# A change to a kernel

A Trainium2 kernel in raw Bass. Each change is traced through the code before it is run; then its result is given, and at the end why.

## The inputs

From the reference program:

~~~python
D_MODEL = 2048
BATCH = 1
SEQ = 256
DEPTH = 1
HEAD_DIM = 64
N_HEADS_SWA = 16
N_KV_SWA = 2
N_HEADS_FOX = 16
WINDOW = 128
BLOCK = 128
D_FF = 5632
CONV_WIDTH = 3
EPS = 1e-6
D_SWA = N_HEADS_SWA * HEAD_DIM
D_KV_SWA = N_KV_SWA * HEAD_DIM
D_FOX = N_HEADS_FOX * HEAD_DIM
D_MIX = D_SWA + D_FOX
D_IN = D_SWA + 2 * D_KV_SWA + 3 * D_FOX + N_HEADS_FOX
MIX_WIDTH = D_MODEL
HEAD_DIM_2 = 128
SB_HEADS = 8
SB_WIDTH = SB_HEADS * HEAD_DIM_2
SB_BLOCK = 128
GLA_HEADS = 4
GLA_HEAD_V = HEAD_DIM_2
GLA_HEAD_K = HEAD_DIM_2 // 2
GLA_WIDTH = GLA_HEADS * GLA_HEAD_V
GLA_KEY_WIDTH = GLA_HEADS * GLA_HEAD_K
GLA_GATE_RANK = 16
GLA_GATE_TAU = 16.0
GLA_CHUNK = 64
SGU_GROUPS = 4
SGU_WIDTH = MIX_WIDTH - SB_WIDTH - GLA_WIDTH
SGU_GROUP_DIM = SGU_WIDTH // SGU_GROUPS
SGU_CHUNK = 128
N_MIX_HEADS = MIX_WIDTH // HEAD_DIM_2
N_MEM = 256
XA_HEADS = 4
XA_HEAD_DIM = 128
XA_WIDTH = XA_HEADS * XA_HEAD_DIM
IN_WIDTH = sum(IN_SPLITS)
_drawn_inputs = setup_inputs
def setup_inputs(seed=0):
    out = dict(first_inputs(seed))
    for name, value in second_inputs(seed + 1).items():
        if name != "x":
            out[name + "_2"] = value
    return out
def setup_inputs(seed=0):
    import zlib
    import numpy as np
    out = dict(_drawn_inputs(seed))
    spreads = {}
    factors = {'conv_b': 3.208,
     'norm_mix_2': 5.144,
     'b_gla_gate_2': 7.893,
     'sgu_norm_2': 8.0,
     'b_sgu_2': 6.186,
     'out_norm_2': 8.0,
     'norm_xattn_2': 8.0,
     'norm_mem_2': 8.0,
     'final_norm_2': 2.76}
    for name, (base, spread) in spreads.items():
        noise = np.random.default_rng([zlib.crc32(name.encode()), seed]).standard_normal(out[name].shape)
        drawn = base * np.exp(spread * noise) if base else spread * noise
        out[name] = __import__('jax').numpy.asarray(drawn.astype(out[name].dtype))
    for name, factor in factors.items():
        out[name] = (out[name] * factor).astype(out[name].dtype)
    return out
~~~

## The kernel

This version passes the check below. Parts that the changes do not touch are left out, as marked.

~~~python
from contextlib import ExitStack
import concourse.bass as bass
from concourse import mybir
F32 = mybir.dt.float32
F32R = mybir.dt.float32r
BF16 = mybir.dt.bfloat16
I32 = mybir.dt.int32
ALU = mybir.AluOpType
ACT = mybir.ActivationFunctionType
AX = mybir.AxisListType.X
P = 128
S = 256
# ... lines 13 to 21 left out
D_FF = 5632
FFT = D_FF // P
# ... lines 24 to 34 left out
W = 512
PIECE = 1024
SLOTS = 4
PLAN = (
    [("kv_a", 4), ("q_a", 8), ("q_a", 8), ("v_b", 8), ("v_b", 8), ("q_b", 8), ("k_b", 8), ("q_b", 8), ("k_b", 8)]
    + [("w_out", 8)] * 4 + [("w_up", 8)] * 22 + [("w_down", 24)] * 4
    + [("gla_qk", 8), ("gla_v", 8)] + [("sb_q", 8)] * 2 + [("sb_k", 8)] * 2 + [("sb_v", 8)] * 2
    + [("gla_g", 8), ("sgu_u", 8), ("sgu_v", 8), ("sgu_g", 8)] + [("sb_g", 8)] * 2
    + [("xk", 8), ("xv", 8)] + [("w_out2", 8)] * 4 + [("xq", 8)] + [("xo", 2)] * 4
)
FIRST_PIECE = [sum(n for _, n in PLAN[:g]) for g in range(len(PLAN) + 1)]
GROUP = {}
for _g, (_name, _n) in enumerate(PLAN):
# ... lines 48 to 53 stand in the diff
GAIN_ROWS = BSGU_AT + SGU_GROUPS
PHASES = ["pre_mix", "grp", "pre_ffn", "norm_mix_2", "norm_mem_2", "out_norm_2", "norm_xattn_2"]
READER = [GROUP[n][0] for n in ("kv_a", "w_out", "w_up", "gla_qk", "xk", "w_out2", "xq")]
# ... lines 57 to 59 left out
def build(nc, A, out):
    with ExitStack() as ctx:
        def sem(name):
            return ctx.enter_context(nc.semaphore(name))
        def region(specs):
            with ExitStack() as scope:
                return [scope.enter_context(nc.sbuf_tensor(n, shape, dt)) for n, shape, dt in specs]
        def keep(name, shape, dt=F32):
# ... lines 68 to 86 stand in the diff
        (work, mix_gain, qaT, kaT, ka2, va, qbT, kbT, vb, eye2, eye_f, distm, foxm, probs, probsT, biased, sink, sink8,
         bf, fz, fm, fa, lf2, c8, cT2, gain_rows, conv_rows, junk, junk_d) = region([
             ("work", [P, NB, D], F32), ("mix_gain", [P, D], F32), ("qaT", [P, 8, S], F32), ("kaT", [P, S], F32),
# ... lines 90 to 94 left out
             ("cT2", [P, S], F32R), ("gain_rows", [GAIN_ROWS, P], F32), ("conv_rows", [2 * FFT, 4, P], F32),
             ("junk", [P, 2048], BF16), ("junk_d", [P, 2048], BF16)])
        g_hi, g_lo, cv_gate, cv_val, coef = region([
            ("g_hi", [P, FFT, S], F32R), ("g_lo", [P, FFT, S], F32R), ("cv_gate", [P, 4, S], F32),
            ("cv_val", [P, 4, S], F32), ("coef", [P, 2, 4, 4], F32)])
        with ExitStack() as scope:
# ... lines 101 to 103 left out
            with ExitStack() as inner:
                def part(name, shape, dt=F32):
                    return inner.enter_context(nc.sbuf_tensor(name, shape, dt))
                gqk = part("gqk", [P, 2, 2, S])
                gvv = part("gvv", [P, NB, 512])
                la = part("la", [P, NB, S])
                bT = part("bT", [P, 2, S])
# ... lines 111 to 131 left out
            sb_one = loc("sb_one", [P, P])
            tri_neg = loc("tri_neg", [P, P])
            ones_neg = loc("ones_neg", [P, P])
# ... lines 135 to 147 stand in the diff
                def part(name, shape, dt=F32):
                    return inner.enter_context(nc.sbuf_tensor(name, shape, dt))
                z_s = part("z_s", [P, 2, 384])
                z_m = part("z_m", [P, 2, 384])
                z_e = part("z_e", [P, 2, 384])
                z_p = part("z_p", [P, 2, 384])
                z_a = part("z_a", [P, 2, 384])
            with ExitStack() as inner:
                def part(name, shape, dt=F32):
                    return inner.enter_context(nc.sbuf_tensor(name, shape, dt))
                out_gain = part("out_gain", [P, D])
                junk2 = part("junk2", [P, 2048], BF16)
                junk2_d = part("junk2_d", [P, 2048], BF16)
        bank = [ctx.enter_context(nc.psum_tensor(f"bank{i}", [P, 512], F32)) for i in range(4)]
        upper = ctx.enter_context(nc.psum_tensor("upper", [P, 4, 512], F32))
        bank += [upper[:, i, :] for i in range(4)]
        raw_loaded = [sem(f"raw_loaded{i}") for i in range(SLOTS)]
        hi_ready, lo_ready, mm_done = sem("hi_ready"), sem("lo_ready"), sem("mm_done")
        banks_free = sem("banks_free")
        x_loaded = [sem("x_loaded0"), sem("x_loaded1")]
        rows_loaded, consts_loaded = sem("rows_loaded"), sem("consts_loaded")
        conv_loaded, conv_T, conv_ready = sem("conv_loaded"), sem("conv_T"), sem("conv_ready")
        fr_loaded, fr_split_hi, fr_split_lo, fr_done = sem("fr_loaded"), sem("fr_split_hi"), sem("fr_split_lo"), sem("fr_done")
        ident_ready, pool_ready, dve_ready = sem("ident_ready"), sem("pool_ready"), sem("dve_ready")
        rows_T, tables_ready, first_row = sem("rows_T"), sem("tables_ready"), sem("first_row")
# ... lines 173 to 179 stand in the diff
        scores_done, biased_done, row_max, neg_max, exp_done, den_done, recip_done, probs_T, probsT_copied, pv_done, out_done = [
            sem(n) for n in ("scores_done", "biased_done", "row_max", "neg_max", "exp_done", "den_done", "recip_done",
                             "probs_T", "probsT_copied", "pv_done", "out_done")]
        gain_loaded, y_scaled, x_added = sem("gain_loaded"), sem("y_scaled"), sem("x_added")
        sq_first, mul_first, sums_ready = sem("sq_first"), sem("mul_first"), sem("sums_ready")
# ... lines 185 to 190 stand in the diff
            sem(n) for n in ("cleared", "rel_ready", "decayed", "qk_decayed", "level_scores", "level_added", "gla_out", "gla_copied")]
        z_done, zs_done, zabs_done, zexp_done, zln_done, zmask_done, zmax_done, sp_done, spm_done, inc_done, t_done, a_done, so_done, so_copied = [
            sem(n) for n in ("z_done", "zs_done", "zabs_done", "zexp_done", "zln_done", "zmask_done", "zmax_done", "sp_done",
                             "spm_done", "inc_done", "t_done", "a_done", "so_done", "so_copied")]
        sgu_sq, sgu_mean, sgu_root, sgu_rstd, sgu_vn, sguT_done, sguT_ready, sgu_mixed, sgu_done = [
            sem(n) for n in ("sgu_sq", "sgu_mean", "sgu_root", "sgu_rstd", "sgu_vn", "sguT_done", "sguT_ready", "sgu_mixed", "sgu_done")]
        mem_loaded, hsq_done, hsum_done, hmean, hroot, hrstd, hscaled, hgated = [
            sem(n) for n in ("mem_loaded", "hsq_done", "hsum_done", "hmean", "hroot", "hrstd", "hscaled", "hgated")]
        xs_done, xmax_done, xneg_done, xexp_done, xrecip_done, xnorm_done, xpT_done, xpT_copied, xo_done, xo_hi, xo_lo = [
            sem(n) for n in ("xs_done", "xmax_done", "xneg_done", "xexp_done", "xrecip_done", "xnorm_done", "xpT_done",
                             "xpT_copied", "xo_done", "xo_hi", "xo_lo")]
        out_scaled0, out_scaled, stored, x_gained = sem("out_scaled0"), sem("out_scaled"), sem("stored"), sem("x_gained")
        def st(k, n=2):
# ... lines 204 to 211 stand in the diff
            return 2 * (g + 1) + off
        def piece_size(u):
            g = max(i for i in range(len(PLAN)) if FIRST_PIECE[i] <= u)
            return P * 4 if PLAN[g][0] == "w_down" and u - FIRST_PIECE[g] >= 20 else PIECE
        block = ctx.enter_context(nc.Block())
        @block.sync
        def _(sp):
            def load(src, row, kcs, col, w, u, i=None, step=0):
                s = u % SLOTS
                if u >= SLOTS:
                    sp.wait_ge(lo_ready, u - SLOTS + 1 + (0 if i is None else i * step))
                rows = src[row:row + kcs * P]
                cols = rows[:, col:col + w] if i is None or isinstance(col, int) else rows[:, bass.ds(col, w)]
                sp.dma_start(wide(raw, s, kcs, w), cols.rearrange("(k p) n -> p k n", p=P)).then_inc(raw_loaded[s], 16)
            def group(src, col, g, i=None, step=0, pieces=(2,) * 8, w=W):
                row = 0
                for j, kcs in enumerate(pieces):
                    load(src, row, kcs, col, w, FIRST_PIECE[g] + j, i, step)
                    row += kcs * P
            w_in = A["w_in"][0]
            xr = A["x"][0].rearrange("(b p) d -> b p d", p=P)
# ... lines 233 to 236 left out
            def gain(name, lo, n, src):
                r = GAIN_AT[name] + lo
                sp.dma_start(gain_rows[r:r + n, :], src[0].rearrange("(k p) -> k p", p=P)).then_inc(rows_loaded, 16)
            gain("grp", 0, 8, A["grp_swa_g"])
            gain("grp", 8, 8, A["grp_fox_g"])
            gain("pre_ffn", 0, 16, A["pre_ffn_g"])
            gain("norm_mix_2", 0, 16, A["norm_mix_2"])
            gain("out_norm_2", 0, 16, A["out_norm_2"])
            gain("norm_mem_2", 0, 16, A["norm_mem_2"])
            gain("norm_xattn_2", 0, 16, A["norm_xattn_2"])
            sp.dma_start(gain_rows[BSGU_AT:BSGU_AT + SGU_GROUPS, :], A["b_sgu_2"][0]).then_inc(rows_loaded, 16)
            for g, col in enumerate([QA, QA + W, VB, VB + W, QB, KB, QB + W, KB + W], 1):
                group(w_in, col, g)
            with sp.Fori(0, 2) as i:
                for e in range(2):
                    group(A["w_out"][0], i * (2 * W) + e * W, GROUP["w_out"][e], i, 16)
            with sp.Fori(0, 11) as i:
                for e in range(2):
                    group(A["w_up"][0], i * W + e * D_FF, GROUP["w_up"][e], i, 16)
            with sp.Fori(0, 2) as i:
                for e in range(2):
                    group(A["w_down"][0], i * (2 * W) + e * W, GROUP["w_down"][e], i, 48, pieces=DOWN)
            w_in2 = A["w_in_2"][0]
            sp.wait_ge(fr_split_lo, 1)
            sp.dma_start(fr_raw[:, :, :], w_in2[:, GLR:GLR + 16].rearrange("(k p) n -> p k n", p=P)).then_inc(fr_loaded, 16)
            group(w_in2, GLQ, GROUP["gla_qk"][0])
# ... lines 263 to 276 left out
            with sp.Fori(0, 2) as i:
                for e in range(2):
                    group(A["w_out_2"][0], i * (2 * W) + e * W, GROUP["w_out2"][e], i, 16)
            group(A["w_xq_2"][0], 0, GROUP["xq"][0])
            for e in range(4):
                group(A["w_xo_2"][0], e * W, GROUP["xo"][e], pieces=(2, 2))
# ... lines 283 to 290 left out
        def _(pool):
# ... lines 292 to 304 left out
            pool.dma_start(conv_rows[:, 0:3, :], A["conv_w"][0].rearrange("c (t p) -> t c p", p=P)).then_inc(conv_loaded, 16)
            pool.dma_start(conv_rows[:, 3, :], A["conv_b"][0].rearrange("(t p) -> t p", p=P)).then_inc(conv_loaded, 16)
            pool.dma_start(sink[:, :], A["sinks"][0].partition_broadcast(P)).then_inc(consts_loaded, 16)
            pool.dma_start(bf[:, :], A["b_forget"][0].rearrange("(h a) -> h a", a=1)).then_inc(consts_loaded, 16)
# ... lines 309 to 326 left out
                for half in range(2):
                    pool.dma_start(ka2[half * HD:(half + 1) * HD, kv, half, :], kaT[kv * HD:(kv + 1) * HD, :]).then_inc(k_copied, 16)
            pool.dma_start(mix_gain[:, :], A["post_mix_g"][0].partition_broadcast(P)).then_inc(gain_loaded, 16)
# ... lines 330 to 339 stand in the diff
            pool.memset(sb_one[:, :], 1.0).then_inc(second_pool, 1)
            pool.memset(tri_neg[:, :], -1.0).then_inc(second_pool, 1)
            pool.memset(ones_neg[:, :], -1.0).then_inc(second_pool, 1)
# ... lines 343 to 350 left out
            pool.dma_start(out_gain[:, :], A["final_norm_2"].partition_broadcast(P)).then_inc(gain_loaded, 16)
        @block.scalar
        def _(act):
            def split(u, i=None, step=0, n=None):
                if u >= TOTAL:
                    return
                s = u % SLOTS
                n = n or piece_size(u)
# ... lines 359 to 365 stand in the diff
                    split(u + j + SLOTS - 1, i, step)
                    if side and j:
                        side(j - 1)
                if side and not take:
                    side(n - 1)
                act.wait_ge(mm_done, FIRST_PIECE[g + 1] + (0 if i is None else i * step))
                if take:
                    take()
                if side and take:
                    side(n - 1)
            def out_of(g, b):
                return bank[2 * (g % 2) + b][:, :]
            def copy_out(dst, g, b=0, func=ACT.Copy):
                act.activation(dst, out_of(g, b), func).then_inc(banks_free, 1)
            def warm(k, func):
                act.wait_ge(dve_ready, 1)
                act.activation(stat[:, 240 + k:241 + k], ones[:, 0:1], func)
            def phase(n, side=None):
                at = GAIN_AT[PHASES[n]]
                if n == 0:
                    act.wait_ge(tables_ready, 1)
                for c in range(KC):
                    if side and c % 4 == 0 and c // 4 < SLOTS - 1:
# ... lines 389 to 391 left out
                    ins = act.activation(hT_hi[:, c, :], bank[pair_bank(n, c // 2)][:, c % 2 * S:(c % 2 + 1) * S], ACT.Copy,
                                         scale=gains[:, at + c:at + c + 1])
                    if c % 2:
                        ins.then_inc(hiT_done, 1)
            def scale_part(dst, src, n, factor):
                act.wait_ge(rstd_ready, n)
                for b in range(NB):
                    act.activation(dst[:, b, 3 * W:D], src[:, b, 3 * W:D], ACT.Copy, scale=factor(b, 3)).then_inc(scaled_act, 1)
            n_squares = [0]
            def square(src, col, done, jk):
                if done is squares:
# ... lines 403 to 409 left out
            act.dma_start(gain_rows[0:KC, :], A["pre_mix_g"][0].rearrange("(k p) -> k p", p=P)).then_inc(first_row, 16)
# ... lines 411 to 419 left out
            act.activation(fr_hi[:, :, :], fr_raw[:, :, :], ACT.Copy).then_inc(fr_split_hi, 1)
            def probs_copy(i):
# ... lines 422 to 424 left out
                act.activation(probsT[:, i % 2, :], bank[6][:, 0:384], ACT.Copy).then_inc(probsT_copied, 1)
# ... lines 426 to 461 left out
            act.activation(kaT[:, :], bank[0][:, 0:S], ACT.Copy).then_inc(banks_free, 1)
# ... lines 463 to 474 left out
            def k_halves(g, pair):
                act.wait_ge(k_cleared, 2)
                act.activation(kbT[0:HD, pair:pair + 2, 0, :], out_of(g, 0)[0:HD, :].rearrange("p (a b) -> p a b", a=2), ACT.Copy)
                act.activation(kbT[HD:P, pair:pair + 2, 1, :], out_of(g, 0)[HD:P, :].rearrange("p (a b) -> p a b", a=2),
                               ACT.Copy).then_inc(banks_free, 1)
# ... lines 480 to 488 left out
            def squares_out(g, i, jk, n):
                m = i * 2 + n % 4
                act.activation(jk[:, 0:W], out_of(g, 0), ACT.Square, accum_out=part_sq[:, 0, bass.ds(m, 1)]).then_inc(sq_first, 1)
                act.wait_ge(mul_first, n + 1 + i * 2)
                act.activation(jk[:, W:2 * W], out_of(g, 1), ACT.Square, accum_out=part_sq[:, 1, bass.ds(m, 1)]).then_inc(banks_free, 1)
# ... lines 494 to 511 left out
            def taps(e, i):
                g = GROUP["w_up"][e]
# ... lines 514 to 519 left out
            def glu_hi(i):
                act.wait_ge(glu_done, i + 1)
                act.activation(g_hi[:, bass.ds(i * 4, 4), :], cv_val[:, :, :], ACT.Copy).then_inc(g_hi_done, 1)
            def up(i, last=None):
                group(GROUP["w_up"][0], i, 16, side=lambda j: glu_hi(last) if j == 2 and last is not None else None)
                taps(0, i)
                def gelu(j):
                    if j == 1:
                        act.wait_ge(banks_free, evacuated(GROUP["w_up"][0]) + i * 4)
                        act.activation(cv_gate[:, :, :], cv_gate[:, :, :], ACT.Gelu_apprx_tanh).then_inc(gelu_done, 1)
                group(GROUP["w_up"][1], i, 16, side=gelu)
                act.wait_ge(g_lo_done, i) if last is not None else None
                taps(1, i)
            up(0)
            with act.Fori(1, 11) as i:
# ... lines 535 to 537 left out
            for i in range(2):
                for e in range(2):
                    g = GROUP["w_down"][e]
# ... lines 541 to 549 left out
            act.activation(fr_hi[:, :, :], fr_raw[:, :, :], ACT.Copy).then_inc(fr_split_hi, 1)
            phase(3)
            g = GROUP["gla_qk"][0]
            group(g)
# ... lines 554 to 560 stand in the diff
                act.wait_ge(gate_logits, 1)
                act.activation(la[:, :, :].rearrange("p a b -> p (a b)"), bank[5][:, :], ACT.Abs).then_inc(ga_abs, 1)
                act.wait_ge(ga_abs, 1)
# ... lines 564 to 566 left out
            def decay_sums():
                act.wait_ge(cum_done, 1)
                act.activation(bT[:, :, :].rearrange("p a b -> p (a b)"), bank[6][:, :], ACT.Copy, scale=1.0 / GATE_TAU).then_inc(b_ready, 1)
# ... lines 570 to 578 left out
            def gla_side(n):
# ... lines 580 to 585 left out
                if n == 22:
                    act.wait_ge(gla_out, 2)
                    act.activation(mix2[:, 0, 1024:1536], bank[6][:, :], ACT.Copy).then_inc(gla_copied, 1)
            dsts = [(sbq, 0), (sbq, 4), (sbk, 0), (sbk, 4)]
            for n in range(6):
                g = GROUP["sb_q"][0] + n
# ... lines 592 to 594 left out
                else:
                    copy_out(sbv[:, 0, W * (n - 4):W * (n - 3)], g)
            def stick(i):
                if i < SB_HEADS:
# ... lines 599 to 603 left out
                    act.activation(z_s[:, s, :], bank[4][:, 0:384], ACT.Copy, scale=WIDE_SCALE).then_inc(zs_done, 1)
# ... lines 605 to 668 left out
            g = GROUP["xq"][0]
            group(g, take=lambda: copy_out(mix2[:, 0, 0:W], g))
# ... lines 671 to 676 left out
            def x_probs(h):
# ... lines 678 to 680 left out
                act.activation(x_pT[:, h % 2, :], bank[4 + h][:, :], ACT.Copy).then_inc(xpT_copied, 1)
            def x_out_hi(h):
                act.wait_ge(xo_done, h + 1)
                act.activation(hT_hi[:, h, :], bank[4 + h][:, 0:S], ACT.Copy).then_inc(xo_hi, 1)
# ... lines 685 to 697 left out
            for e in range(4):
                g = GROUP["xo"][e]
                group(g)
                for b in range(NB):
                    act.wait_ge(banks_free, evacuated(g) - 1 + b)
                    act.activation(junk2[:, b * W:(b + 1) * W], x_tok[:, b, e * W:(e + 1) * W], ACT.Square,
# ... lines 704 to 708 left out
            for c in range(2):
                act.activation(mem_tok[:, 0, c * D // 2:(c + 1) * D // 2], x_tok[:, 0, c * D // 2:(c + 1) * D // 2], ACT.Copy,
                               scale=st(16)[:, 0:1]).then_inc(out_scaled0, 1)
        @block.vector
        def _(dve):
            def split(u, i=None, step=0, n=None):
                if u >= TOTAL:
                    return
# ... lines 717 to 723 stand in the diff
                    split(u + j + SLOTS - 1, i, step)
                    if side and j:
                        side(j - 1)
                if side and not take:
                    side(n - 1)
                dve.wait_ge(mm_done, FIRST_PIECE[g + 1] + (0 if i is None else i * step))
                if take:
                    take()
                if side and take:
                    side(n - 1)
# ... lines 734 to 737 left out
            def phase(n, side=None):
                at = GAIN_AT[PHASES[n]]
                for c in range(KC):
                    if side and c % 4 == 0 and c // 4 < SLOTS - 1:
# ... lines 742 to 744 left out
                    dve.scalar_tensor_tensor(out=hT_lo[:, c, :], in0=bank[pair_bank(n, c // 2)][:, c % 2 * S:(c % 2 + 1) * S],
                                             scalar=gains[:, at + c:at + c + 1], in1=hT_hi[:, c, :].bitcast(F32),
                                             op0=ALU.mult, op1=ALU.subtract).then_inc(loT_done, 1)
# ... lines 748 to 755 left out
            def square1(src, col, n, jk):
                dve.tensor_tensor_reduce(jk, src, src, 1.0, 0.0, ALU.mult, ALU.add, col).then_inc(squares_d, 1)
                dve.wait_ge(squares_d, n)
            def scale_rows(dst, src, factor):
                for c in range(3):
                    for b in range(NB):
                        dve.tensor_scalar(dst[:, b, c * W:(c + 1) * W], src[:, b, c * W:(c + 1) * W], factor(b, c), None,
                                          ALU.mult).then_inc(scaled, 1)
            n_sums = [0]
            def total_squares(k, n=4):
                dve.tensor_reduce(st(k), part_sq[:, :, 0:n], AX, ALU.add).then_inc(sums_ready, 1)
# ... lines 767 to 773 stand in the diff
            dve.wait_ge(x_loaded[1], 16)
            square1(x_tok[:, 1, 0:D // 2], part_sq[:, 1, 0:1], 1, junk_d[:, 0:D // 2])
            dve.wait_ge(squares, 2)
# ... lines 777 to 785 left out
            dve.tensor_tensor(fr_lo[:, :, :], fr_raw[:, :, :], fr_hi[:, :, :].bitcast(F32), ALU.subtract).then_inc(fr_split_lo, 1)
            def bias(i):
# ... lines 788 to 796 left out
                else:
                    for b, (lo, hi) in enumerate(((0, 128), (128, 384))):
                        dve.scalar_tensor_tensor(out=biased[:, s, lo:hi], in0=bank[4 + s][:, lo:hi], scalar=c8[:, b, h:h + 1],
                                                 in1=foxm[:, lo:hi], op0=ALU.add, op1=ALU.add).then_inc(biased_done, 1)
# ... lines 801 to 835 left out
            dve.tensor_scalar(sink8[:, :], sink[:, :], HD ** 0.5, None, ALU.mult).then_inc(dve_ready, 1)
            dve.tensor_copy(eye2[:, :], eye_f[:, :]).then_inc(dve_ready, 1)
# ... lines 838 to 845 left out
            dve.tensor_tensor(fa[:, :], fm[:, :], fa[:, :], ALU.subtract).then_inc(f_log, 1)
            for g in (1, 2):
                group(g)
                copy_out(qaT[:, 4 * (g - 1) + 2:4 * g, :].rearrange("p a b -> p (a b)"), g)
                if g == 1:
# ... lines 851 to 858 left out
                    dve.tensor_copy(conv[:, :, :].rearrange("p a b -> p (a b)"), bank[4][:, 0:4 * 2 * FFT]).then_inc(conv_ready, 1)
                    dve.tensor_copy(gains[:, KC:GAIN_ROWS], bank[4][:, 4 * 2 * FFT + KC:4 * 2 * FFT + GAIN_ROWS]).then_inc(tables_ready, 1)
                else:
# ... lines 862 to 865 left out
                    dve.scalar_tensor_tensor(out=cT2[32:48, :], in0=bank[7][32:48, 0:S], scalar=-HD ** 0.5,
                                             in1=cT2[32:48, :].bitcast(F32), op0=ALU.mult, op1=ALU.subtract).then_inc(f_c, 1)
# ... lines 868 to 930 left out
            def glu(i):
                dve.wait_ge(gelu_done, i + 1)
                dve.wait_ge(banks_free, evacuated(GROUP["w_up"][1]) + i * 4)
                dve.tensor_tensor(cv_val[:, :, :], cv_gate[:, :, :], cv_val[:, :, :], ALU.mult).then_inc(glu_done, 1)
            def glu_lo(i):
                dve.wait_ge(g_hi_done, i + 1)
                dve.tensor_tensor(g_lo[:, bass.ds(i * 4, 4), :], cv_val[:, :, :], g_hi[:, bass.ds(i * 4, 4), :].bitcast(F32),
                                  ALU.subtract).then_inc(g_lo_done, 1)
            def up(i, last=None):
                if last is not None:
                    dve.wait_ge(banks_free, evacuated(GROUP["w_up"][1]) + last * 4)
# ... lines 942 to 973 left out
            dve.tensor_tensor(fr_lo[:, :, :], fr_raw[:, :, :], fr_hi[:, :, :].bitcast(F32), ALU.subtract).then_inc(fr_split_lo, 1)
# ... lines 975 to 998 left out
            def gate_logs():
                dve.wait_ge(ga_ln, 1)
                dve.scalar_tensor_tensor(out=la[:, :, :].rearrange("p a b -> p (a b)"), in0=bank[5][:, :], scalar=0.0,
                                         in1=la[:, :, :].rearrange("p a b -> p (a b)"), op0=ALU.min, op1=ALU.subtract).then_inc(ga_log, 1)
# ... lines 1003 to 1005 left out
            def level(n):
# ... lines 1007 to 1018 left out
                dve.tensor_tensor(halves(decay[:, 1, :], 0), ref, bv[:, :, 0:half], ALU.subtract).then_inc(rel_ready, 1)
                dve.wait_ge(decayed, n + 1)
                if n == 0:
                    dve.wait_ge(banks_free, evacuated(GROUP["gla_qk"][0]))
# ... lines 1023 to 1027 left out
            def collect(n):
# ... lines 1029 to 1033 left out
                if n == 0:
                    dve.tensor_copy(heads(inter[:, :]), pairs(0)).then_inc(level_added, 2)
# ... lines 1036 to 1088 left out
            def sgu_norm():
# ... lines 1090 to 1095 left out
                dve.wait_ge(second_loaded, 64)
# ... lines 1097 to 1195 left out
            def x_out_lo(h):
                dve.wait_ge(xo_hi, h + 1)
                dve.tensor_tensor(hT_lo[:, h, :], bank[4 + h][:, 0:S], hT_hi[:, h, :].bitcast(F32), ALU.subtract).then_inc(xo_lo, 1)
# ... lines 1199 to 1210 left out
            for e in range(4):
                g = GROUP["xo"][e]
                group(g)
                onto_x(g, None, 0, e * W)
                dve.wait_ge(gain_loaded, 48)
                for b in range(NB):
# ... lines 1217 to 1220 left out
                    dve.tensor_tensor(x_tok[:, b, e * W:(e + 1) * W], x_tok[:, b, e * W:(e + 1) * W], out_gain[:, e * W:(e + 1) * W],
# ... lines 1222 to 1230 left out
        def _(pe):
            def three(o, l_hi, l_lo, r_hi, r_lo, start, stop):
                pe.matmul(o, l_hi, r_hi, start=start, stop=False, skip_group_check=True)
                pe.matmul(o, l_hi, r_lo, start=False, stop=False, skip_group_check=True)
                return pe.matmul(o, l_lo, r_hi, start=False, stop=stop, skip_group_check=True)
            def group(g, mode, i=None, step=0, kcs=(2,) * 8, a_hi=hT_hi, a_lo=hT_lo, first=None, chunks=False, heads=False, side=None):
                u = FIRST_PIECE[g]
                pair = 2 * (g % 2)
                if g >= 2:
                    pe.wait_ge(banks_free, 2 * (g - 1) + (0 if i is None else i * (4 if step else 0)))
                k = 0
                total = sum(kcs)
# ... lines 1243 to 1249 stand in the diff
                        if heads:
                            pe.wait_ge(xo_lo, k + 1)
                        if chunks:
                            pe.wait_ge(g_lo_done, 10 + (k >= 40))
                        if mode == "tok":
                            for b in range(NB):
                                ins = three(bank[pair + b][:, :], a_hi[:, k, b * P:(b + 1) * P], a_lo[:, k, b * P:(b + 1) * P],
                                            hi[:, c, :], lo[:, c, :], k == 0, k == total - 1)
                        else:
                            for ft in range(4):
                                o = bank[pair + ft // 2][:, ft % 2 * S:(ft % 2 + 1) * S]
                                ins = three(o, hi[:, c, ft * P:(ft + 1) * P], lo[:, c, ft * P:(ft + 1) * P],
                                            a_hi[:, k, :], a_lo[:, k, :], k == 0 and ft % 2 == 0, k == total - 1)
                        k += 1
                    ins.then_inc(mm_done, 1)
                    if side:
                        side(j)
            def phase(n, src, done, done_act=None):
                g = READER[n]
                for q in range(KC // 2):
                    if q == 0 or done_act and q in (2, 4):
                        pe.wait_ge(scaled, done + 2 * (q // 2) + 2)
                    if done_act and q == 6:
                        pe.wait_ge(scaled_act, done_act)
# ... lines 1274 to 1279 left out
                            ins = pe.transpose(bank[pair_bank(n, q)][:, c % 2 * S + b * P:c % 2 * S + (b + 1) * P],
                                               src[:, b, c * P:(c + 1) * P], ident[:, :])
                    ins.then_inc(tr_done, 1)
# ... lines 1283 to 1289 stand in the diff
            pe.wait_ge(tables_ready, 1)
            stay_warm(7, 48)
            phase(0, work, 0, 2)
            for j in range(4):
                pe.wait_ge(lo_ready, j + 1)
                hi, lo = wide(w_hi, j, 4, 256), wide(w_lo, j, 4, 256)
                for c in range(4):
                    k = 4 * j + c
                    pe.wait_ge(loT_done, max(k + 1, 4))
                    for m in range(2):
                        ins = three(bank[m][:, 0:S], hi[:, c, m * P:(m + 1) * P], lo[:, c, m * P:(m + 1) * P],
                                    hT_hi[:, k, :], hT_lo[:, k, :], k == 0, k == KC - 1)
                ins.then_inc(mm_done, 1)
            pe.wait_ge(fr_split_lo, 1)
            for k in range(KC):
                ins = three(bank[7][0:16, 0:S], fr_hi[:, k, :], fr_lo[:, k, :], hT_hi[:, k, :], hT_lo[:, k, :], k == 0, k == KC - 1)
            ins.then_inc(fr_done, 1)
            pe.wait_ge(dve_ready, 3)
            pe.wait_ge(pool_ready, 13)
            def to_tokens():
# ... lines 1310 to 1320 left out
                for c in range(4):
                    pe.transpose(bank[4][:, c * 2 * FFT:(c + 1) * 2 * FFT], conv_rows[:, c, :], ident[0:2 * FFT, 0:2 * FFT])
                pe.transpose(bank[4][:, 4 * 2 * FFT:4 * 2 * FFT + GAIN_ROWS], gain_rows[:, :], ident[0:GAIN_ROWS, 0:GAIN_ROWS]
                             ).then_inc(conv_T, 1)
            def forget_sums():
                pe.wait_ge(lf_ready, 1)
                pe.matmul(bank[6][:, 0:16], tri[:, :], lf2[:, 0, 0:16], start=True, stop=True)
                pe.matmul(bank[6][:, 16:32], ones[:, :], lf2[:, 0, 0:16], start=True, stop=False)
                pe.matmul(bank[6][:, 16:32], tri[:, :], lf2[:, 1, 0:16], start=False, stop=True)
                pe.matmul(bank[7][:, 0:128], lf2[:, 0, :], tri[:, :], start=True, stop=True)
                pe.matmul(bank[7][:, 128:256], lf2[:, 0, :], ones[:, :], start=True, stop=False)
                pe.matmul(bank[7][:, 128:256], lf2[:, 1, :], tri[:, :], start=False, stop=True).then_inc(f_cum, 1)
            def scores(i):
# ... lines 1334 to 1349 left out
                for b, (lo, hi) in enumerate(((0, 128), (128, 384))):
# ... lines 1351 to 1354 left out
                    else:
                        pe.matmul(o[:, lo:hi], qbT[:, h // 2, b * P:(b + 1) * P], kbT[:, h // 2, h % 2, 0:n],
                                  start=True, stop=False)
                        ins = pe.matmul(o[:, lo:hi], eye2[:, h:h + 1].broadcast_to([P, P]), cT2[:, 0:n], start=False, stop=True)
# ... lines 1359 to 1387 left out
            group(1, "T")
            to_tokens()
            group(2, "T")
# ... lines 1391 to 1393 left out
            for n, g in enumerate((5, 6, 7, 8)):
                group(g, "T", side=lambda j, n=n: head(8 + 4 * n + j // 2) if j % 2 else None)
# ... lines 1396 to 1399 left out
            with pe.Fori(0, 2) as i:
                for e in range(2):
                    group(GROUP["w_out"][e], "tok", i, 16, first=1 if e == 0 else None)
            for n in (1, 2, 3, 4):
                stay_warm(7, 8)
# ... lines 1405 to 1414 stand in the diff
                stay_warm(7, 8)
                pe.wait_ge(x_added, n)
            stay_warm(7, 8)
            phase(3, mix2, 18, 8)
            pe.wait_ge(fr_split_lo, 2)
            group(GROUP["gla_qk"][0], "T", first=3)
            for k in range(KC):
                ins = three(bank[4][0:16, 0:S], fr_hi[:, k, :], fr_lo[:, k, :], hT_hi[:, k, :], hT_lo[:, k, :], k == 0, k == KC - 1)
            ins.then_inc(fr_done, 1)
            def gate_mm(j):
                if j == 3:
# ... lines 1426 to 1433 stand in the diff
                pe.wait_ge(ga_log, 1)
                for t in range(2):
                    o = bank[6][:, t * S:(t + 1) * S]
                    pe.matmul(o[:, 0:P], la[:, 0, t * P:(t + 1) * P], tri[:, :], start=True, stop=True)
                    pe.matmul(o[:, P:S], la[:, 0, t * P:(t + 1) * P], ones[:, :], start=True, stop=False)
# ... lines 1439 to 1455 left out
            def gla_values():
                pe.wait_ge(level_added, 18)
                pe.wait_ge(b_ready, 1)
                for h in range(GLA_HEADS):
# ... lines 1460 to 1462 left out
                    pe.matmul(bank[7][:, c], inter[:, a], gvv[:, 0, c], start=True, stop=False)
# ... lines 1464 to 1472 left out
            for n in range(6):
                group(GROUP["sb_q"][0] + n, "T" if n < 4 else "tok",
                      side=lambda j, n=n: gla_side(4 * n + j // 2) if j % 2 else None)
            def stick(i):
                if i < SB_HEADS:
                    if i == 0:
                        pe.wait_ge(gla_copied, 2)
                        pe.wait_ge(banks_free, evacuated(GROUP["sb_k"][1]))
# ... lines 1481 to 1525 left out
            group(GROUP["xk"][0], "T", first=4)
            group(GROUP["xv"][0], "tok")
            phase(5, mix2, 30)
            with pe.Fori(0, 2) as i:
                for e in range(2):
                    group(GROUP["w_out2"][e], "tok", i, 16, first=5 if e == 0 else None)
            stay_warm(7, 16)
            phase(6, mem_tok, 32, 12)
            group(GROUP["xq"][0], "T", first=6)
            pe.wait_ge(banks_free, evacuated(GROUP["xq"][0]))
# ... lines 1536 to 1556 left out
            x_values(1)
            x_turn(3)
            x_values(2)
# ... lines 1560 to 1565 stand in the diff
        'w_xq_2', 'w_xkv_2', 'w_xo_2', 'final_norm_2']
def kernel(**inputs):
    import numpy as np
# ... lines 1569 to 1580 left out
~~~

## The check

Each version is built for the chip and then run in the instruction-level simulator with its race detector on. The run must end, and the outputs must be finite and agree with the reference within bounds. A version can fail by a data race, a semaphore race, a deadlock, NaN or inf, wrong values, a read of memory that it has not written, or a refusal by the build. The simulator fills memory that was never written with NaN and refuses most reads of bytes that still belong to an earlier tile.

## Change 1, to the kernel above

~~~diff
--- before.py
+++ after.py
@@ -48,6 +48,17 @@
     GROUP.setdefault(_name, []).append(_g)
 TOTAL = FIRST_PIECE[-1]
 DOWN = [2] * 20 + [1] * 4
+ROOM = 128
+AT = {GROUP["w_up"][0] + e: 24 for e in range(22)}
+AT.update({GROUP["q_a"][0]: 4, GROUP["q_a"][1]: 8, GROUP["q_b"][0]: 12, GROUP["k_b"][0]: 16, GROUP["q_b"][1]: 20,
+           GROUP["k_b"][1]: 28, GROUP["gla_qk"][0]: 32, GROUP["sb_q"][0]: 36, GROUP["sb_q"][1]: 40,
+           GROUP["sb_k"][0]: 48, GROUP["sb_k"][1]: 56, GROUP["xk"][0]: 64, GROUP["xq"][0]: 60})
+PIECE_AT = [AT.get(g, 0) for g, (_, n) in enumerate(PLAN) for _ in range(n)]
+for _name, _before in (("w_up", "w_out"), ("w_down", "w_up"), ("xq", "w_out2")):
+    for _j in range(SLOTS - 1):
+        PIECE_AT[FIRST_PIECE[GROUP[_name][0]] + _j] = AT.get(GROUP[_before][0], 0)
+def place(u, i=None, step=0):
+    return PIECE_AT[u + (0 if i is None else i * step if isinstance(i, int) else step)]
 GAINS = ["pre_mix", "grp", "pre_ffn", "norm_mix_2", "out_norm_2", "norm_mem_2", "norm_xattn_2"]
 GAIN_AT = {n: i * KC for i, n in enumerate(GAINS)}
 BSGU_AT = KC * len(GAINS)
@@ -68,19 +79,22 @@
             return ctx.enter_context(nc.sbuf_tensor(name, shape, dt))
         x_tok = keep("x_tok", [P, NB, D])
         raw = keep("raw", [P, SLOTS, PIECE])
-        w_hi = keep("w_hi", [P, SLOTS, PIECE], F32R)
-        w_lo = keep("w_lo", [P, SLOTS, PIECE], F32R)
+        w_hi = keep("w_hi", [P, SLOTS, PIECE + ROOM], F32R)
+        w_lo = keep("w_lo", [P, SLOTS, PIECE + ROOM], F32R)
         ident = keep("ident", [P, P])
         tri = keep("tri", [P, P])
         ones = keep("ones", [P, P])
         gains = keep("gains", [P, GAIN_ROWS])
-        conv = keep("conv", [P, 4, 2 * FFT])
+        (conv,) = region([("conv", [P, 4, 2 * FFT], F32)])
+        (gate_up,) = region([("gate_up", [17, S], F32)])
+        keep("conv_place", [P, 4, 2 * FFT])
         fr_raw = keep("fr_raw", [P, KC, 16])
         fr_hi = keep("fr_hi", [P, KC, 16], F32R)
         fr_lo = keep("fr_lo", [P, KC, 16], F32R)
         stat = keep("stat", [P, 4 * 64])
-        idle = keep("idle", [P, S], BF16)
+        idle = ones[:, :].bitcast(BF16)
         part_sq = keep("part_sq", [P, NB, 8])
+        keep("spacer", [P, 24])
         hT_hi, hT_lo = region([("hT_hi", [P, KC, S], F32R), ("hT_lo", [P, KC, S], F32R)])
         y_tok, ffn_gain = region([("y_tok", [P, NB, D], F32), ("ffn_gain", [P, D], F32)])
         hold = ctx.enter_context(nc.sbuf_tensor("h_place", [P, 2 * KC * S], F32))
@@ -135,13 +149,11 @@
             with ExitStack() as inner:
                 def part(name, shape, dt=F32):
                     return inner.enter_context(nc.sbuf_tensor(name, shape, dt))
-                rT = part("rT", [16, S])
-                wgu = part("wgu", [16, S])
-                bgg = part("bgg", [1, S])
                 decay = part("decay", [P, 2, 2 * S])
                 qkd = part("qkd", [P, 2, 2, S])
                 acc = part("acc", [P, NB, 512])
                 inter = part("inter", [P, 512])
+                rT = inter[0:17, 0:S]
                 prod = part("prod", [P, 512])
                 levels = part("levels", [P, 8, P])
             with ExitStack() as inner:
@@ -173,7 +185,7 @@
         va_T, va_ready, lf_T, lf_ready, lf_cleared = [sem(n) for n in ("va_T", "va_ready", "lf_T", "lf_ready", "lf_cleared")]
         squares, mean_ready, root_ready, rstd_ready, scaled = (
             sem("squares"), sem("mean_ready"), sem("root_ready"), sem("rstd_ready"), sem("scaled"))
-        squares_d, scaled_act, idle_ready = sem("squares_d"), sem("scaled_act"), sem("idle_ready")
+        squares_d, scaled_act = sem("squares_d"), sem("scaled_act")
         tr_done, hiT_done, loT_done = sem("tr_done"), sem("hiT_done"), sem("loT_done")
         k_copied, k_cleared = sem("k_copied"), sem("k_cleared")
         f_z, f_abs, f_exp, f_ln, f_min, f_log, f_cum, f_c = [sem("f_" + n) for n in ("z", "abs", "exp", "ln", "min", "log", "cum", "c")]
@@ -185,6 +197,7 @@
         coef_ready, conv_tap2, conv_tap1, gelu_done, glu_done, g_hi_done, g_lo_done = [
             sem(n) for n in ("coef_ready", "conv_tap2", "conv_tap1", "gelu_done", "glu_done", "g_hi_done", "g_lo_done")]
         second_loaded, second_pool, second_dve = sem("second_loaded"), sem("second_pool"), sem("second_dve")
+        r_one = sem("r_one")
         r_copied, gate_logits, ga_abs, ga_exp, ga_ln, ga_log, cum_done, b_ready = [
             sem(n) for n in ("r_copied", "gate_logits", "ga_abs", "ga_exp", "ga_ln", "ga_log", "cum_done", "b_ready")]
         cleared, rel_ready, decayed, qk_decayed, level_scores, level_added, gla_out, gla_copied = [
@@ -204,8 +217,8 @@
             return stat[:, 4 * k:4 * k + n]
         def head_factor(b, c):
             return stat[:, 4 + 2 * b + c // 2:5 + 2 * b + c // 2]
-        def wide(t, s, kcs, w):
-            return t[:, s, 0:kcs * w].rearrange("p (k n) -> p k n", k=kcs)
+        def wide(t, s, kcs, w, at=0):
+            return t[:, s, at:at + kcs * w].rearrange("p (k n) -> p k n", k=kcs)
         def broadcast(ap, shape):
             return ap.unsqueeze(2).broadcast_to(shape)
         def evacuated(g, off=0):
@@ -330,10 +343,11 @@
             pool.wait_ge(mm_done, FIRST_PIECE[GROUP["w_down"][0]])
             pool.dma_start(ffn_gain[:, :], A["post_ffn_g"][0].partition_broadcast(P)).then_inc(gain_loaded, 16)
             pool.wait_ge(mm_done, FIRST_PIECE[GROUP["gla_qk"][0]])
-            pool.dma_start(wgu[:, :], A["w_gla_gate_up_2"][0]).then_inc(second_loaded, 16)
-            pool.dma_start(bgg[:, :], A["b_gla_gate_2"][0].rearrange("(a n) -> a n", a=1)).then_inc(second_loaded, 16)
+            pool.dma_start(gate_up[0:16, :], A["w_gla_gate_up_2"][0]).then_inc(second_loaded, 16)
+            pool.dma_start(gate_up[16:17, :], A["b_gla_gate_2"][0].rearrange("(a n) -> a n", a=1)).then_inc(second_loaded, 16)
             pool.dma_start(sgu_gain[:, :], A["sgu_norm_2"][0].partition_broadcast(P)).then_inc(second_loaded, 16)
             pool.dma_start(w_sgu[:, :, :], A["w_sgu_2"][0].rearrange("g t s -> t g s")).then_inc(second_loaded, 16)
+            pool.memset(rT[:, :], 1.0).then_inc(r_one, 1)
             pool.iota(xor_s[:, :], [[0, P]], base=0, channel_multiplier=1).then_inc(second_pool, 1)
             pool.iota(xor_t[:, :], [[1, P]], base=0, channel_multiplier=0).then_inc(second_pool, 1)
             pool.memset(sb_neg[:, :], 0.0).then_inc(second_pool, 1)
@@ -359,7 +373,8 @@
                 act.wait_ge(raw_loaded[s], 16 * (u // SLOTS + 1) + (0 if i is None else i * (16 * step // SLOTS)))
                 if u >= SLOTS:
                     act.wait_ge(mm_done, u - SLOTS + 1 + (0 if i is None else i * step))
-                act.activation(w_hi[:, s, 0:n], raw[:, s, 0:n], ACT.Copy).then_inc(hi_ready, 1)
+                at = place(u, i, step)
+                act.activation(w_hi[:, s, at:at + n], raw[:, s, 0:n], ACT.Copy).then_inc(hi_ready, 1)
             def group(g, i=None, step=0, side=None, take=None):
                 u, n = FIRST_PIECE[g], PLAN[g][1]
                 for j in range(n):
@@ -554,7 +569,8 @@
             act.activation(gqk[:, 0, :, :].rearrange("p a b -> p (a b)"), out_of(g, 0), ACT.Copy, scale=HD ** -0.5).then_inc(banks_free, 1)
             g = GROUP["gla_v"][0]
             act.wait_ge(fr_done, 2)
-            act.activation(rT[:, :], bank[4][0:16, 0:S], ACT.Copy).then_inc(r_copied, 1)
+            act.wait_ge(r_one, 1)
+            act.activation(rT[0:16, :], bank[4][0:16, 0:S], ACT.Copy).then_inc(r_copied, 1)
             group(g)
             copy_out(gvv[:, 0, :], g)
             def gate_logs():
@@ -717,7 +733,9 @@
                 s = u % SLOTS
                 n = n or piece_size(u)
                 dve.wait_ge(hi_ready, u + 1 + (0 if i is None else i * step))
-                dve.tensor_tensor(w_lo[:, s, 0:n], raw[:, s, 0:n], w_hi[:, s, 0:n].bitcast(F32), ALU.subtract).then_inc(lo_ready, 1)
+                at = place(u, i, step)
+                dve.tensor_tensor(w_lo[:, s, at:at + n], raw[:, s, 0:n], w_hi[:, s, at:at + n].bitcast(F32),
+                                  ALU.subtract).then_inc(lo_ready, 1)
             def group(g, i=None, step=0, side=None, take=None):
                 u, n = FIRST_PIECE[g], PLAN[g][1]
                 for j in range(n):
@@ -767,7 +785,6 @@
                 n_sums[0] += 1
                 dve.wait_ge(sums_ready, n_sums[0])
             dve.memset(ones[:, :], 1.0).then_inc(dve_ready, 1)
-            dve.memset(idle[:, :], 0.0).then_inc(idle_ready, 1)
             dve.memset(lf2[:, :, :], 0.0).then_inc(lf_cleared, 1)
             dve.wait_ge(rows_T, 1)
             dve.tensor_copy(gains[:, 0:KC], bank[6][:, 0:KC]).then_inc(tables_ready, 1)
@@ -1243,7 +1260,8 @@
                 for j, n in enumerate(kcs):
                     s = (u + j) % SLOTS
                     pe.wait_ge(lo_ready, u + j + 1 + (0 if i is None else i * step))
-                    hi, lo = wide(w_hi, s, n, W), wide(w_lo, s, n, W)
+                    at = place(u + j, i, step)
+                    hi, lo = wide(w_hi, s, n, W, at), wide(w_lo, s, n, W, at)
                     for c in range(n):
                         if first is not None:
                             pe.wait_ge(loT_done, first * KC + max(k + 1, 4))
@@ -1283,7 +1301,7 @@
             def stay_warm(o, n):
                 for _ in range(n):
                     pe.matmul(bank[o][:, 0:S], idle[:, 0:P], idle[:, :], start=True, stop=True)
-            pe.wait_ge(idle_ready, 1)
+            pe.wait_ge(dve_ready, 1)
             pe.wait_ge(ident_ready, 2)
             pe.wait_ge(first_row, 16)
             pe.transpose(bank[6][:, 0:KC], gain_rows[0:KC, :], ident[0:KC, 0:KC]).then_inc(rows_T, 1)
@@ -1405,10 +1423,12 @@
                 pe.wait_ge(x_added, n)
             stay_warm(7, 8)
             phase(2, work, 12, 6)
-            with pe.Fori(0, 11) as i:
+            for e in range(2):
+                group(GROUP["w_up"][e], "T", 0, 16, first=2 if e == 0 else None)
+            with pe.Fori(1, 11) as i:
                 for e in range(2):
-                    group(GROUP["w_up"][e], "T", i, 16, first=2 if e == 0 else None)
-            with pe.Fori(0, 2) as i:
+                    group(GROUP["w_up"][e], "T", i, 16)
+            for i in range(2):
                 for e in range(2):
                     group(GROUP["w_down"][e], "tok", i, 48, kcs=DOWN, a_hi=g_hi, a_lo=g_lo, chunks=True)
             for n in (5, 6, 7, 8):
@@ -1426,8 +1446,7 @@
                     pe.wait_ge(r_copied, 1)
                     pe.wait_ge(second_loaded, 64)
                     for b in range(NB):
-                        pe.matmul(bank[5][:, b * S:(b + 1) * S], rT[:, b * P:(b + 1) * P], wgu[:, :], start=True, stop=False)
-                        ins = pe.matmul(bank[5][:, b * S:(b + 1) * S], ones[0:1, :], bgg[:, :], start=False, stop=True)
+                        ins = pe.matmul(bank[5][:, b * S:(b + 1) * S], rT[:, b * P:(b + 1) * P], gate_up[:, :], start=True, stop=True)
                     ins.then_inc(gate_logits, 1)
             group(GROUP["gla_v"][0], "tok", side=gate_mm)
             def gate_sums():
@@ -1560,6 +1579,11 @@
             x_values(3)
             for e in range(4):
                 group(GROUP["xo"][e], "tok", kcs=(2, 2), heads=e == 0)
+            for at in (32, 64):
+                for n in range(12):
+                    pe.matmul(bank[4][:, :], hT_hi[:, n, 0:P], w_hi[:, n % 2, at:at + W], start=True, stop=True)
+            for n in range(6):
+                three(bank[4][:, 0:S], w_hi[:, n % 2, 2:2 + P], w_lo[:, n % 2, 2:2 + P], hT_hi[:, n, :], hT_lo[:, n, :], True, True)
 _INS = ['x', 'pre_mix_g', 'w_in', 'b_forget', 'sinks', 'grp_swa_g', 'grp_fox_g', 'w_out', 'post_mix_g', 'pre_ffn_g',
         'w_up', 'conv_w', 'conv_b', 'w_down', 'post_ffn_g', 'mem_2', 'norm_mix_2', 'w_in_2', 'w_gla_gate_up_2',
         'b_gla_gate_2', 'sgu_norm_2', 'w_sgu_2', 'b_sgu_2', 'out_norm_2', 'w_out_2', 'norm_xattn_2', 'norm_mem_2',
~~~

### Trace

**Step 1. Hunks in order.**
- Constants: `ROOM`, `AT`, `PIECE_AT` and `place()` choose a column offset per weight piece inside a slot.
- Allocation: `w_hi` and `w_lo` grow to 1152 columns. `conv` and a new `gate_up` share bytes, held by `conv_place`. `idle` becomes a BF16 view of `ones`, and `spacer` is added.
- GLA part: `rT`, `wgu`, `bgg` go, and `rT` becomes `inter[0:17, 0:S]`.
- Semaphores: `idle_ready` removed, `r_one` added. `wide` gains `at`.
- Pool: weights and bias load into `gate_up`, and a memset of `rT` to 1.0 is added.
- ACT: split writes at `at`, and the `rT` copy waits for `r_one`. DVE: split uses `at`, and the `idle` memset is gone.
- PE: reads at `at`, waits `dve_ready`, peels `w_up` trip 0, unrolls `w_down` in Python, uses one gate matmul of K=17, and ends with extra matmuls into `bank[4]`.

**Step 2. Offsets in straight groups.** Do writer and reader agree when `i` is None? Both call `place(u)`, the same table entry. Pieces 0..3 (kv_a) get 0, and the PE's unchanged `wide(w_hi, j, 4, 256)` reads at 0. Group 1 gets 4, group 8 gets 28, xk gets 64. The largest end is 64+1024 = 1088, inside 1152.

**Step 3. Register loops.** `place` uses `PIECE_AT[u + step]` whatever the trip.
- w_out, step 16: its own pieces give 0. The prefetch at e=1, j=5..7 reaches u+8..u+10, plus 16, which are the first three w_up pieces. The override sets them to `AT.get(w_out)` = 0. On trip 0 the real pieces belong to w_out[2], also 0. The PE reads 0.
- w_up trip 0 uses the int 0. The PE reads pieces 0..2 at 0 and pieces 3..7 at 24. The writer prefetched the first three at 0 in w_out and the rest at 24 through `up(0)`. This is why the PE trip had to be peeled.
- w_up trips 1..10: every lookup lands in w_up at +16, giving 24, prefetches included. On trip 10 the prefetch really holds w_down pieces 0..2, written at 24. The override for `w_down` gives 24 to exactly those three.
- w_out2: its last prefetch holds xq pieces 0..2 at 0, and the override gives 0. The remaining xq pieces are at 60.

**Step 4. w_down.** The PE now has int i: i=0 reads 24 for three pieces and then 0; i=1 starts at `PIECE_AT[u+48]` = 0. ACT prints `for i in range(2)`, so its indices are exact, and its final prefetch writes gla_qk at 32, where the PE reads. The DVE loop head lies in omitted lines; a register there would put w_down[2]'s prefetched `w_lo` at 32. The printed ACT form gives no sign of that, but it stays unproved.

**Step 5. Slot reuse.** Can a shifted write hit a piece still being read? ACT still waits `mm_done, u - SLOTS + 1`, which covers the whole earlier use of the slot. DVE waits `hi_ready, u + 1`, which follows that wait. Whole-slot ordering makes the offset irrelevant.

**Step 6. PE waits after peeling.** The `first=2` wait on `loT_done` now occurs only in trip 0. The count never falls, and the later trips follow in PE order. The bank wait with int i=0 adds 0, and i=1 in w_down adds 4, as the register did. The counts match.

**Step 7. Space.** Keeps in bytes: 16384 + 16384 + 18432 + 18432 + 1536 + 464 + 1408 + 3072 + 1024 + 64 + 96 = 77296. `h_place` adds 32768, making 110064. The g region is 45056·2 + 4096·2 + 128 = 98432, total 208496. The Trainium skill's SBUF page leaves about 208 KiB, so this branch fits by about 4,300. The work region and the second scope have omitted members, so their totals cannot be formed. Their common growth is 4096+96−512 = 3680. The GLA part drops 3072, net +608; the z and output parts (15360 and 16384) were already well below the old GLA part (23552).

**Step 8. `gate_up` over `conv`.** Could a tap still read `conv`? Pool waits `mm_done, FIRST_PIECE[GROUP["w_down"...` only for ffn_gain; the gate load waits for `FIRST_PIECE[GROUP["gla_qk"][0]]`. Those w_down matmuls needed `g_lo_done` at 11, which follows the last GLU and so the last taps. `conv_place` has `conv`'s size, so no later buffer intrudes. Closed.

**Step 9. `rT` in `inter`.** Row 16 must be 1.0: memset of 17 rows, then `r_one`, then the ACT copy of rows 0..15, then `r_copied`, then the PE. `second_loaded` still gets four DMAs, 64. K is 17 on both operands, starting at partition 0; the product adds 1·bias. The first visible `inter` write is `collect(0)`, downstream of gate_logits, the logs, decay and level scores. Closed on that side.
Earlier aliases: the memset is after the last w_down matmul, so g_hi and g_lo are idle. ACT may still be squaring into a junk buffer. Whether `inter` overlaps it depends on which junk buffer that is, and the left-out lines say that.

**Step 10. `idle` as `ones`.** 128 fp32 words give 256 BF16 elements, enough for `idle[:, :]` with N=256. The values are 0 and 1.0, finite. The first DVE instruction increments `dve_ready`, and the PE waits for it. No printed wait on `idle_ready` remains. Warm-up results are overwritten by later start matmuls.

**Step 11. Tail matmuls.** Are the operands written? Slots 0 and 1 of `w_hi` hold xo pieces at 0..1023; reads cover 32..575 and 2..129. The PE waited `lo_ready` for every piece, and no split follows `TOTAL`. `hT_hi` chunks 0..11 were written in phase 6, and 0..3 again by `x_out_hi`, all waited for. Is `bank[4]` idle? Its last visible readers are `x_out_hi(0)` and `x_out_lo(0)`, and `heads=True` waited for `xo_lo` up to 4. The xo groups use banks 0..3, so no ScalarE or VectorE read shares bank 4. Nothing reads the results.

**Step 12. Weighing.** No printed line yields a failure. The riskiest new access is the prefetched piece read across a group boundary, closed by the override loop over `("w_up","w_out"), ("w_down","w_up"), ("xq","w_out2")`. What remains is the omitted DVE loop form, the unseen totals and the early memset of `inter`. The forecast is that the version passes.

Verdict before the run: it passes the check (chance of passing: 77 in 100).

### Result

The version passed the check. It also gave the right result on a Trainium2 chip.

## Why change 1 passed

A near version failed with a data race:

~~~text
PsumBankConflict: PSUM bank conflict (core 0): PE WRITE(upper) and the earlier PE WRITE(upper) both use PSUM bank 5, partitions 0-31, and nothing orders them: the earlier instruction is PE instruction #8017 and engine PE is only synchronized with PE instructions through #7968. PSUM collision: two Tensor Engine matmuls from different row tiles (stationary operands at SBUF partitions 0 and 32, tiling mode 32x128) write the same PSUM bank quadrant (partitions 0-127 and 0-127) without ordering. The PE array runs different row tiles of one tiling mode concurrently; on trn2 this is NRT error 1004 (PSUM_COLLISION) at 4 or more fp32 columns per matmul and silently wrong sums at 1-2 columns.
[cut]
~~~

From that version to this one (the hunks that bear on the fault; 5 others are left out):

~~~diff
--- before.py
+++ after.py
@@ -87,5 +87,5 @@
         gains = keep("gains", [P, GAIN_ROWS])
         (conv,) = region([("conv", [P, 4, 2 * FFT], F32)])
-        (gate_up,) = region([("gate_up", [33, S], F32)])
+        (gate_up,) = region([("gate_up", [17, S], F32)])
         keep("conv_place", [P, 4, 2 * FFT])
         fr_raw = keep("fr_raw", [P, KC, 16])
@@ -150,9 +150,9 @@
                 def part(name, shape, dt=F32):
                     return inner.enter_context(nc.sbuf_tensor(name, shape, dt))
-                rT = part("rT", [16, S])
                 decay = part("decay", [P, 2, 2 * S])
                 qkd = part("qkd", [P, 2, 2, S])
                 acc = part("acc", [P, NB, 512])
                 inter = part("inter", [P, 512])
+                rT = inter[0:17, 0:S]
                 prod = part("prod", [P, 512])
                 levels = part("levels", [P, 8, P])
@@ -198,4 +198,5 @@
             sem(n) for n in ("coef_ready", "conv_tap2", "conv_tap1", "gelu_done", "glu_done", "g_hi_done", "g_lo_done")]
         second_loaded, second_pool, second_dve = sem("second_loaded"), sem("second_pool"), sem("second_dve")
+        r_one = sem("r_one")
         r_copied, gate_logits, ga_abs, ga_exp, ga_ln, ga_log, cum_done, b_ready = [
             sem(n) for n in ("r_copied", "gate_logits", "ga_abs", "ga_exp", "ga_ln", "ga_log", "cum_done", "b_ready")]
@@ -344,7 +345,8 @@
             pool.wait_ge(mm_done, FIRST_PIECE[GROUP["gla_qk"][0]])
             pool.dma_start(gate_up[0:16, :], A["w_gla_gate_up_2"][0]).then_inc(second_loaded, 16)
-            pool.dma_start(gate_up[32:33, :], A["b_gla_gate_2"][0].rearrange("(a n) -> a n", a=1)).then_inc(second_loaded, 16)
+            pool.dma_start(gate_up[16:17, :], A["b_gla_gate_2"][0].rearrange("(a n) -> a n", a=1)).then_inc(second_loaded, 16)
             pool.dma_start(sgu_gain[:, :], A["sgu_norm_2"][0].partition_broadcast(P)).then_inc(second_loaded, 16)
             pool.dma_start(w_sgu[:, :, :], A["w_sgu_2"][0].rearrange("g t s -> t g s")).then_inc(second_loaded, 16)
+            pool.memset(rT[:, :], 1.0).then_inc(r_one, 1)
             pool.iota(xor_s[:, :], [[0, P]], base=0, channel_multiplier=1).then_inc(second_pool, 1)
             pool.iota(xor_t[:, :], [[1, P]], base=0, channel_multiplier=0).then_inc(second_pool, 1)
@@ -568,5 +570,6 @@
             g = GROUP["gla_v"][0]
             act.wait_ge(fr_done, 2)
-            act.activation(rT[:, :], bank[4][0:16, 0:S], ACT.Copy).then_inc(r_copied, 1)
+            act.wait_ge(r_one, 1)
+            act.activation(rT[0:16, :], bank[4][0:16, 0:S], ACT.Copy).then_inc(r_copied, 1)
             group(g)
             copy_out(gvv[:, 0, :], g)
@@ -1445,6 +1447,5 @@
                     pe.wait_ge(second_loaded, 64)
                     for b in range(NB):
-                        pe.matmul(bank[5][:, b * S:(b + 1) * S], rT[:, b * P:(b + 1) * P], gate_up[0:16, :], start=True, stop=False)
-                        ins = pe.matmul(bank[5][:, b * S:(b + 1) * S], ones[32:33, :], gate_up[32:33, :], start=False, stop=True)
+                        ins = pe.matmul(bank[5][:, b * S:(b + 1) * S], rT[:, b * P:(b + 1) * P], gate_up[:, :], start=True, stop=True)
                     ins.then_inc(gate_logits, 1)
             group(GROUP["gla_v"][0], "tok", side=gate_mm)
~~~

The easiest place to break is the gate product in `bank[5]`. This version issues one matmul per block: `rT[:, b * P:(b + 1) * P], gate_up[:, :], start=True, stop=True`, with 17 contraction rows from partition 0. The bias rides in row 16. `pool.memset(rT[:, :], 1.0).then_inc(r_one, 1)` sets that row, and `act.wait_ge(r_one, 1)` precedes the copy into `rT[0:16, :]`, so the memset cannot overwrite it.

The near version added the bias with a second matmul, `ones[32:33, :], gate_up[32:33, :]`, after one on `gate_up[0:16, :]`. Its message reports stationary operands at partitions 0 and 32, tiling mode 32x128, both writing bank 5 unordered. The message names no source line, but these two lines are the printed writes to `bank[5]` whose stationary operands start at partitions 0 and 32, and the version that passed has neither. The deciding rule is stated by the message and by the Trainium skill's PSUM page: different row tiles may not write one bank at once, and software must order them. The kernel before the change also used two matmuls, but `rT`, `wgu[:, :]`, `ones[0:1, :]` and `bgg[:, :]` all started at partition 0, one row tile.

The piece offsets hold as well: the override loop places the prefetches that leave the register loops where the PE reads them.

The trace in hindsight. The forecast was right. Step 9 decided the gate product, with "K is 17 on both operands, starting at partition 0", but it never named the row-tile hazard that this start avoids, so that risk closed only in passing. Steps 2, 3 and 4 carry the offsets, and their numbers recount correctly, as do step 7's 77296 and 208496. Step 4 (DVE loop head), step 7 (unseen totals) and step 9 (what shares bytes with `inter`) rested on left-out lines. The pass settles that the build found room. It also settles that no race or wrong value came from the other two in the simulated run, and the chip result was right too.

To carry over. When small-K matmuls accumulating in one PSUM bank are split or merged, check the start partition of each stationary operand: in one tiling mode, starts in different row tiles that write the same bank quadrant need ordering, while operands starting at partition 0 share a row tile.
